# A change to a kernel

A Trainium2 kernel in raw Bass. Each change is traced through the code before it is run; then its result is given, and at the end why.

## The inputs

From the reference program:

~~~python
D_MODEL = 1024
BATCH = 1
SEQ = 256
DEPTH = 2
CHUNK = 64
Q_BLOCK = 128
NORM_EPS = 1e-6
NEG_INF = -1e30
N_EVEN = (DEPTH + 1) // 2
N_ODD = DEPTH // 2
RWKV_HEAD_DIM = 64
RWKV_WIDTH = D_MODEL // 2
RWKV_HEADS = RWKV_WIDTH // RWKV_HEAD_DIM
DECAY_LORA = 64
ICLR_LORA = 64
GATE_LORA = 160
RWKV_GN_EPS = 1e-5 * RWKV_HEAD_DIM
RWKV_SPLITS = (RWKV_WIDTH, 2 * RWKV_WIDTH, 3 * RWKV_WIDTH,
               3 * RWKV_WIDTH + DECAY_LORA, 3 * RWKV_WIDTH + DECAY_LORA + ICLR_LORA)
RWKV_COLS = 3 * RWKV_WIDTH + DECAY_LORA + ICLR_LORA + GATE_LORA
S5_WIDTH = D_MODEL - RWKV_WIDTH
S5_GROUP = 16
S5_GROUPS = S5_WIDTH // S5_GROUP
S5_STATE = 64
S5_DT_MIN = 1e-3
S5_DT_MAX = 1e-1
IN_COLS = RWKV_COLS + S5_WIDTH
MIX_WIDTH = RWKV_WIDTH + S5_WIDTH
DIFF_HEAD_DIM = 64
DIFF_V_DIM = 2 * DIFF_HEAD_DIM
DIFF_HEADS = D_MODEL // DIFF_V_DIM
DIFF_WIDTH = DIFF_HEADS * DIFF_V_DIM
MEM_LEN = 256
MEM_HEADS = 4
MEM_HEAD_DIM = D_MODEL // MEM_HEADS
D_FF = 2816
N_EXPERTS = 8
TOP_K = 2
def setup_inputs(seed=0):
    out = dict(first_inputs(seed))
    for name, value in second_inputs(seed + 1).items():
        if name != "x":
            out[name + "_2"] = value
    return out
def setup_inputs(seed=0):
    import zlib
    import numpy as np
    out = dict(_drawn_inputs(seed))
    spreads = {}
    factors = {'norm_xattn': 4.277,
     'norm_mem': 3.4,
     'xa_q_gain': 3.645,
     'xa_k_gain': 3.684,
     'rw_k_k': 7.463,
     's5_lam_re': 200.0,
     's5_b_glu': 2.719,
     'da_lam_q1': 25.817,
     'q_norm_2': 3.664,
     'conv_b_2': 5.832,
     'da_q_gain': 4.366,
     'da_k_gain': 4.727,
     'da_lam_k2': 4.632,
     'da_sub_gain': 4.121,
     'moe_b_router': 16.68}
    for name, (base, spread) in spreads.items():
        noise = np.random.default_rng([zlib.crc32(name.encode()), seed]).standard_normal(out[name].shape)
        drawn = base * np.exp(spread * noise) if base else spread * noise
        out[name] = jnp.asarray(drawn.astype(out[name].dtype))
    for name, factor in factors.items():
        out[name] = (out[name] * factor).astype(out[name].dtype)
    return out
~~~

## The kernel

This version passes the check below. Parts that the changes do not touch are left out, as marked.

~~~python
from contextlib import ExitStack
import numpy as np
import concourse.bass as bass
from concourse import mybir
F32 = mybir.dt.float32
F32R = mybir.dt.float32r
ALU = mybir.AluOpType
ACT = mybir.ActivationFunctionType
AX_X = mybir.AxisListType.X
P = 128
T = 256
TT = T // P
# ... lines 13 to 80 left out
        self.sem, self.base, self.total = sem, 0, 0
# ... lines 82 to 84 left out
    def at(self, n):
        return self.base + n
class Chunk:
    def __init__(self, slot, use, src, dst, pos):
        self.slot, self.use, self.src, self.dst, self.pos = slot, use, src, dst, pos
        self.release = None
def build(nc, ins, out, stop):
    with ExitStack() as ctx:
# ... lines 93 to 112 left out
        both = ctx.enter_context(nc.psum_tensor("bank01", [P, 2, 512], F32))
        bank = [both[:, 0], both[:, 1]]
        next_two = ctx.enter_context(nc.psum_tensor("bank23", [P, 2, 512], F32))
# ... lines 116 to 189 left out
        act_own, dve_own = sig("act_own"), sig("dve_own")
# ... lines 191 to 195 left out
        at = [0]
# ... lines 197 to 230 left out
        at[0] = 2 * P
# ... lines 232 to 455 left out
                    for q in range(2):
                        carry_lo(dve, 2 * b + q, gain, False)
                weights.lower(dve, used_up[3])
            @block.scalar
            def _(act):
                for b in range(4):
                    if b < 3 and used_up[b] is not None:
                        weights.upper(act, used_up[b])
                    act.wait_ge(h_new.sem, h_new.at(b + 1))
                    for q in range(2):
                        carry_hi(act, 2 * b + q, gain, False)
                    for q in range(2):
                        carry_square(act, 2 * b + q)
                weights.upper(act, used_up[3])
            gather_squares()
        def tiles_of(chunks, widths=None):
            return [(c, a, min(P, c.dst.shape[2] - a)) for c in chunks for a in range(0, c.dst.shape[2], P)]
        EARLY = 5
        def attend(items, last, on=None, meanwhile=None, left=None):
            rebase()
            mark = used[0]
            C = len(items[0]["comps"])
            D_, S_ = (3, 4) if C == 1 else (2, 3)
            shifted, p, pt = take(D_, C, T), take(4, C, T), take(3, 2, P)
            small = take(4, 8)
            if on is not None:
                o_sq, o_log, o_root = x_sq, x_log, x_root
            scored, soft_in, raised, weighed = sig("scored"), sig("soft_in"), sig("raised"), sig("weighed")
            turned, moved, mixed, stored = sig("turned"), sig("moved"), sig("mixed"), sig("out_copied")
            o_squared, o_summed, o_rooted, o_normed = (sig(n) for n in ("squared", "summed", "rooted", "normed"))
            o_hi, o_lo = sig("parts_hi"), sig("parts_lo")
            N = len(items)
            tail = 0 if on is None else 6
            tiles_before = tile_no[0]
            def head(i, lag):
                hd, odd = divmod(i - lag, 2)
                return hd if on is not None and not odd and 0 <= hd < N // 2 else None
            def scores(i):
                return bank[i % S_][:, 0:C * T].rearrange("p (a b) -> p a b", a=C)
            @block.tensor
            def _(pe):
                for i in range(N + 3 + tail):
                    if i < S_ and tiles_before:
                        own = tiles_before - (tiles_before - 1 - i) % 4
                        pe.wait_ge(evicted.sem, own if i < S_ - 1 else tiles_before)
                    if i < N:
                        nk = items[i]["nk"]
                        if "ready" in items[i]:
                            pe.wait_ge(*items[i]["ready"])
                        if i >= S_:
                            pe.wait_ge(soft_in.sem, soft_in.at(C * (i - S_ + 1)))
                        for c in range(C):
                            prods = items[i]["comps"][c][0]
                            for n, (l, r) in enumerate(prods):
                                mm = pe.matmul(scores(i)[:, c, 0:nk], l, r, start=n == 0, stop=n == len(prods) - 1)
                        mm.then_inc(scored.sem, scored.tick())
                    if 2 <= i < N + 2:
                        j = i - 2
                        pe.wait_ge(weighed.sem, weighed.at(j + 1))
                        if j >= 2:
                            pe.wait_ge(moved.sem, moved.at(j - 1))
                        for kt in range(items[j]["nk"] // P):
                            mm = pe.transpose(bank[4 + j % 2][:, kt * P:(kt + 1) * P],
                                              p[:, j % 4, 0, kt * P:(kt + 1) * P], ident[:])
                        mm.then_inc(turned.sem, turned.tick())
                    if 3 <= i < N + 3:
                        j = i - 3
                        kts = items[j]["nk"] // P
                        pe.wait_ge(moved.sem, moved.at(j + 1))
                        if on is None and j >= 2:
                            pe.wait_ge(stored.sem, stored.at(j - 1))
                        if on is not None and j >= 4 and j % 2 == 0:
                            pe.wait_ge(stored.sem, stored.at(j // 2 - 1))
                        base, rows, vals, _ = items[j]["out"]
                        b, at_ = (bank[6 + j % 2], 0) if on is None else (bank[6 + j // 2 % 2], j % 2 * P)
                        for m, val in enumerate(vals):
                            for kt in range(kts):
                                mm = pe.matmul(b[base:base + rows, at_ + m * P:at_ + (m + 1) * P], val(kt),
                                               pt[:, j % 3, kt], start=kt == 0, stop=kt == kts - 1)
                        mm.then_inc(mixed.sem, mixed.tick())
# ... lines 536 to 541 stand in the diff
                            meanwhile(pe, (o_lo.sem, o_lo.base), range(EARLY - 1) if hd < N // 2 - 1 else (EARLY - 1,))
            if on is not None:
                @block.gpsimd
                def _(pool):
                    for hd in range(N // 2):
                        pool.wait_ge(o_hi.sem, o_hi.at(hd + 1))
                        pool.tensor_tensor(o_parts[:, 1, hd], on[:, hd % 4], o_parts[:, 0, hd].bitcast(F32), ALU.subtract)\
                            .then_inc(o_lo.sem, o_lo.tick())
            @block.vector
            def _(dve):
                for i in range(N + 4 + tail):
                    if i < N:
                        nk = items[i]["nk"]
                        dve.wait_ge(scored.sem, scored.at(i + 1))
                        for c in range(C):
                            if i >= D_:
                                dve.wait_ge(raised.sem, raised.at(C * (i - D_) + c + 1))
                            dve.tensor_tensor_reduce(out=shifted[:, i % D_, c, 0:nk], in0=scores(i)[:, c, 0:nk],
                                                     in1=items[i]["comps"][c][1], scale=-items[i]["scale"],
                                                     scalar=3e38, op0=ALU.add, op1=ALU.min,
                                                     accum_out=small[:, i % 4, 4 * c:4 * c + 1])\
                               .then_inc(soft_in.sem, soft_in.tick())
                    if 1 <= i <= N:
                        j = i - 1
                        nk = items[j]["nk"]
                        sm = small[:, j % 4]
                        dve.wait_ge(raised.sem, raised.at(C * (j + 1)))
                        by_comp = sm[:, 0:4 * C].rearrange("p (c k) -> p c k", c=C)
                        ordered(dve, dve_own, dve.reciprocal(by_comp[:, :, 3], by_comp[:, :, 2]))
                        if C == 2:
                            ordered(dve, dve_own, dve.tensor_scalar(p[:, j % 4, 1, 0:nk], p[:, j % 4, 1, 0:nk], sm[:, 7:8],
                                                                    misc[:, NLAM:NLAM + 1], ALU.mult, ALU.mult))
                            dve.scalar_tensor_tensor(out=p[:, j % 4, 0, 0:nk], in0=p[:, j % 4, 0, 0:nk],
                                                     scalar=sm[:, 3:4], in1=p[:, j % 4, 1, 0:nk], op0=ALU.mult,
                                                     op1=ALU.add).then_inc(weighed.sem, weighed.tick())
                        else:
                            dve.tensor_scalar(p[:, j % 4, 0, 0:nk], p[:, j % 4, 0, 0:nk], sm[:, 3:4], None, ALU.mult)\
                               .then_inc(weighed.sem, weighed.tick())
                    if i == 2 and left is not None:
                        weights.lower(dve, left)
                    if on is None and 4 <= i < N + 4:
                        j = i - 4
                        base, rows, vals, dst = items[j]["out"]
                        dve.wait_ge(mixed.sem, mixed.at(j + 1))
                        src = bank[6 + j % 2][base:base + rows, 0:len(vals) * P].rearrange("p (a b) -> p a b", b=P)
                        ordered(dve, dve_own, dve.tensor_copy(dst[0], src))
                        dve.tensor_tensor(dst[1], src, dst[0].bitcast(F32), ALU.subtract).then_inc(stored.sem, stored.tick())
                    hd = head(i, 8)
                    if hd is not None:
                        dve.wait_ge(o_rooted.sem, o_rooted.at(hd + 1))
                        dve.scalar_tensor_tensor(out=on[:, hd % 4], in0=on[:, hd % 4], scalar=misc[:, 8:9], in1=o_root,
                                                 op0=ALU.mult, op1=ALU.mult).then_inc(o_normed.sem, o_normed.tick())
                weights.lower(dve, last)
            @block.scalar
            def _(act):
                for i in range(N + 2 + tail):
                    if i < N:
                        nk = items[i]["nk"]
                        for c in range(C):
                            act.wait_ge(soft_in.sem, soft_in.at(C * i + c + 1))
                            if i >= 4:
                                act.wait_ge(turned.sem, turned.at(i - 3))
                            sm = small[:, i % 4, 4 * c:4 * c + 4]
                            act.activation(p[:, i % 4, c, 0:nk], shifted[:, i % D_, c, 0:nk], ACT.Exp, bias=sm[:, 0:1],
                                           scale=-1.0, accum_out=sm[:, 2:3]).then_inc(raised.sem, raised.tick())
                    if 2 <= i < N + 2:
                        j = i - 2
                        nk = items[j]["nk"]
                        act.wait_ge(turned.sem, turned.at(j + 1))
                        if j >= 3:
                            act.wait_ge(mixed.sem, mixed.at(j - 2))
# ... lines 613 to 619 stand in the diff
                           .then_inc(o_squared.sem, o_squared.tick())
                        if hd >= 4:
                            act.wait_ge(o_lo.sem, o_lo.at(hd - 3))
                        act.activation(on[:, hd % 4], bank[6 + hd % 2][:, 0:T], ACT.Copy).then_inc(stored.sem, stored.tick())
                    hd = head(i, 8)
                    if hd is not None:
                        act.wait_ge(o_normed.sem, o_normed.at(hd + 1))
                        act.activation(o_parts[:, 0, hd], on[:, hd % 4], ACT.Copy).then_inc(o_hi.sem, o_hi.tick())
                    hd = head(i, 7)
                    if hd is not None:
                        act.wait_ge(o_summed.sem, o_summed.at(hd + 1))
                        ordered(act, act_own, act.activation(o_log, bank[3][:, 0:T], ACT.Ln, scale=1.0 / P,
                                                             bias=misc[:, EPS_COL:EPS_COL + 1]))
                        act.activation(o_root, o_log, ACT.Exp, scale=-0.5).then_inc(o_rooted.sem, o_rooted.tick())
                weights.upper(act, last)
            release(mark)
            return (stored.sem, stored.base) if on is None else (o_lo.sem, o_lo.base)
        def cross_attention(l, plan_, memory=None):
            rebase()
            release(2 * DT * T if memory else 0)
            q, no_bias = take(DT, T), take(T)
            if memory:
                k, v = memory
            else:
                k, v = take(DT, T), take(TT, D)
                xm = take_parts("memory_parts", 2, DT, T)
            if memory:
                buckets, table, future, vec_ = take(384), take(6), take(384), take(384)
                consts_in, boarded = sig("consts_in"), sig("bias_boarded")
                load_const(buckets[0:32], "c_buckets")
                load_const(table[0:32], "rel_bias_2")
                load_const(future[0:6], "c_future")
            assert used[0] <= NORM_AT
            release(OP_AT)
            sq, log, root = take(DT, T), take(T), take(4, T)
            heads = [[2 * i, 2 * i + 1] for i in range(4)]
            G = 4 if memory else 8
            N = 2 * G + (0 if memory else 4)
            first, marks = tile_no[0], []
            squared, summed, rooted, normed = sig("squared"), sig("summed"), sig("rooted"), sig("normed")
            m_hi, m_lo, cleared = sig("parts_hi"), sig("parts_lo"), sig("cleared")
            PAIRED = 3 if memory else 8
            MEMORY_AT = {} if memory else {0: (0, 1), 1: (2, 3), 2: (4,), 3: (5,), 4: (6, 7)}
            ready = x_ready()
            def pair_at(n):
                return (0,) if n == 4 else ((n - 3) // 2,) if n % 2 and 1 <= (n - 3) // 2 < G - 1 else None
            def chunk_of(n):
                return (plan_["q"] if n < 8 else plan_["k"] - 4) + n // 2 if n < 16 else plan_["v"] + n - 16
            def vector_of(n):
                return q[:, n] if n < 8 else k[:, n - 8]
            def gain(n):
                return colv("xa_q_gain" if n < 8 else "xa_k_gain", 1, 2 * l + n % 2)
            @block.gpsimd
            def _(pool):
                pool.memset(no_bias, 0.0).then_inc(cleared.sem, cleared.tick())
                for g in range(PAIRED):
                    pool.wait_ge(squared.sem, squared.at(2 * g + 2))
                    a, b = sq[:, 2 * g % 8], sq[:, (2 * g + 1) % 8]
                    pool.tensor_tensor(a, a, b, ALU.add).then_inc(x_gathered.sem, x_gathered.tick())
            @block.tensor
            def _(pe):
                def sums(g):
                    if g < PAIRED:
                        pe.wait_ge(x_gathered.sem, x_gathered.at(g + 1))
                        mm = pe.matmul(bank[4 + g % 4][:, 0:T], ones[:], sq[:, 2 * g % 8], start=True, stop=True)
                    else:
                        for i in range(2):
                            pe.wait_ge(squared.sem, squared.at(2 * g + i + 1))
                            mm = pe.matmul(bank[4 + g % 4][:, 0:T], ones[:], sq[:, (2 * g + i) % 8], start=i == 0, stop=i == 1)
                    mm.then_inc(summed.sem, summed.tick())
                for n in range(N):
                    if n < 8:
                        marks.append(tile3(pe, chunk_of(n), n % 2 * P, x_parts, ready if n == 0 else None))
                    elif n < 16:
                        marks.append(tile3(pe, chunk_of(n), n % 2 * P, xm,
                                           (lambda i: (m_lo.sem, m_lo.at(i + 1))) if n == 8 else None))
                    else:
                        if n % 2 == 0:
                            banks = [None, None]
                        done = wide_rows(pe, chunk_of(n), n % 2, banks, xm)
# ... lines 700 to 802 left out
        def up_and_down(xp, acts, c0, free, ready, after=None, wide=False, begin=None, emptied=None,
                        by_token=None, halves_from=None):
# ... lines 805 to 3715 left out
~~~

## The check

Each version is built for the chip and then run in the instruction-level simulator with its race detector on. The run must end, and the outputs must be finite and agree with the reference within bounds. A version can fail by a data race, a semaphore race, a deadlock, NaN or inf, wrong values, a read of memory that it has not written, or a refusal by the build. The simulator fills memory that was never written with NaN and refuses most reads of bytes that still belong to an earlier tile.

## Change 1, to the kernel above

~~~diff
--- before.py
+++ after.py
@@ -536,6 +536,8 @@
                     hd = head(i, 7)
                     if hd is not None:
                         pe.wait_ge(o_squared.sem, o_squared.at(hd + 1))
+                        if hd:
+                            pe.wait_ge(o_rooted.sem, o_rooted.at(hd))
                         pe.matmul(bank[3][:, 0:T], ones[:], o_sq[:, hd % 2], start=True, stop=True)\
                           .then_inc(o_summed.sem, o_summed.tick())
                         if hd >= N // 2 - 2:
@@ -613,7 +615,7 @@
                         act.activation(pt[:, j % 3, 0:nk // P],
                                        bank[4 + j % 2][:, 0:nk].rearrange("p (a b) -> p a b", b=P),
                                        ACT.Copy).then_inc(moved.sem, moved.tick())
-                    hd = head(i, 6)
+                    hd = head(i, 5)
                     if hd is not None:
                         act.wait_ge(mixed.sem, mixed.at(2 * hd + 2))
                         act.activation(o_sq[:, hd % 2], bank[6 + hd % 2][:, 0:T], ACT.Square)\
~~~

### Trace

1. The diff, hunk by hunk.
- Tensor queue, `head(i, 7)`: for `hd` above 0, a wait on `o_rooted.at(hd)` is added before the ones-matmul into `bank[3]`.
- Scalar queue: `head(i, 6)` becomes `head(i, 5)`. The Square into `o_sq[:, hd % 2]`, the Copy into `on[:, hd % 4]` and both increments move one trip earlier, from i=6+2hd to i=5+2hd.

2. Trip numbers, taking N=16 (8 heads) as an example. Square of head h is now at scalar trip 5+2h: 5, 7, ..., 19. Ln/Exp of h stays at 7+2h (7 to 21), and the `o_parts` copy at 8+2h (8 to 22). The scalar loop ends at trip 23, so none is lost. In trip 5+2h the code order is now Square h, Copy h, then Ln/Exp of h-1. Previously Ln of h-1 preceded Square h by a whole trip.

3. Does `bank[3]` lose its write-after-read order? The matmul of h overwrites what Ln of h-1 reads. `pe.wait_ge(o_squared.sem, o_squared.at(hd + 1))` used to imply that Ln, since Square h came later on the scalar queue. Now Square h is issued first, so that implication is gone. The added `o_rooted.at(hd)` asks for h Exps, heads 0 to h-1. Each Exp follows its Ln through `ordered`, whose result `o_log` it reads. For h=1 the wait is for one Exp, that of head 0; for h=7, seven. Closed by the new wait.

4. Can Square h read its bank before it is filled? It waits `mixed.at(2 * hd + 2)`, items 0 to 2h+1. At h=0, trip 5, items 0 and 1 come from tensor trips 3 and 4. The completion wait itself is unchanged.

5. Can that earlier wait stall? At scalar trip 5, `turned.at(4)` has already been required, and tensor trip 5 supplies it after trip 4's mix. In the middle, h=3, trip 11: `mixed.at(8)` is from tensor trip 10, while `turned.at(10)` is from tensor trip 11. At h=7, trip 19, no turned wait remains; `mixed.at(16)` comes at tensor trip 18, which needs `moved.at(16)` from scalar trip 17. Tensor trip 17 first passes `stored.at(6)` (scalar trip 15) and head 5's sums. No cycle.

6. Can the new wait close a cycle? Tensor trip 7+2h waits for Exp h-1 in scalar trip 5+2h. That scalar trip needs `turned.at(4+2h)` from tensor trip 5+2h, soft_in of vector trip 5+2h, and `o_summed.at(h)` from tensor trip 5+2h. All are earlier. Vector trip 8+2h waits on Exp h of scalar trip 7+2h, which needs vector results only up to trip 7+2h. Every edge points back.

7. Is `o_sq[:, h % 2]` overwritten while the matmul of h-2 reads it? Ln of h-2 waits `o_summed.at(h-1)` at scalar trip 3+2h, before Square h at 5+2h on the same queue. For h=2: trip 7 before trip 9. Ordered.

8. Is `on[:, h % 4]` free? For h=4, trip 13, `o_lo.at(1)` covers pool's read of head 0; its `o_hi` came at scalar trip 8 after `o_normed`. For h=7, trip 19, `o_lo.at(4)` follows `o_hi` of head 3 at trip 14. Both sit behind the scalar queue.

9. `o_root`: Exp h at 7+2h still follows the `o_normed.at(h)` wait in trip 6+2h. The vector read of `on` for h still waits for Exp h, now two trips after its Copy; the Trainium skill calls ScalarE's queue strict FIFO.

10. Banks 6 and 7: the tensor engine refills head h's bank at item 2h+4 after `stored.at(h+1)`, incremented by the Copy behind the Square. `meanwhile` has its body left out; before its first call at h=6 the tensor queue has passed `moved.at(16)` in trip 18, `o_squared.at(7)` and now `o_rooted.at(6)`. Nothing earlier guaranteed there is dropped: Square 6 still follows trip 17's move.

11. Semaphores: `o_rooted` is raised here only by the scalar Exp, in order, and the new wait uses the phase base through `at`. A new waiter adds no increment.

12. Weighing: the riskiest access is the `bank[3]` overwrite against Ln of the previous head, and `pe.wait_ge(o_rooted.sem, o_rooted.at(hd))` closes it. No fault was found in the printed lines; a pass is forecast.

Verdict before the run: it passes the check (chance of passing: 91 in 100).

### Result

The version passed the check. It also gave the right result on a Trainium2 chip.

## Why change 1 passed

A near version failed with a data race:

~~~text
PsumBankConflict: PSUM bank conflict (core 0): PE WRITE(bank23) and the earlier Activation READ(bank23) both use PSUM bank 3, partitions 0-31, and nothing orders them: the earlier instruction is Activation instruction #530 and engine PE is only synchronized with Activation instructions through #528.
Prior Instruction I-7300 : ACT Activation wait:S[summed]>=23 out=[dt.float32@scratch_set+11832:[[33600, 128], [1, 256]]] in=[dt.float32@bank23_set+512:[[1024, 128], [1, 256]], dt.float32@misc_set:[[16, 128], [1, 1]], 0.0078125, 0] func=ActivationFunctionType.Ln  update:S[act_own]++1
[cut]
~~~

From that version to this one:

~~~diff
--- before.py
+++ after.py
@@ -537,4 +537,6 @@
                     if hd is not None:
                         pe.wait_ge(o_squared.sem, o_squared.at(hd + 1))
+                        if hd:
+                            pe.wait_ge(o_rooted.sem, o_rooted.at(hd))
                         pe.matmul(bank[3][:, 0:T], ones[:], o_sq[:, hd % 2], start=True, stop=True)\
                           .then_inc(o_summed.sem, o_summed.tick())
~~~

The change moves Square of head h from scalar trip 6+2h to 5+2h, the trip that also holds Ln of head h-1, and Square is issued first. `o_squared.at(hd + 1)` therefore no longer implies that Ln of the previous head has finished reading `bank[3][:, 0:T]`, which the next ones-matmul overwrites. In the earlier kernel that Ln stood a whole trip, 5+2h against 6+2h, ahead of Square, so `o_squared` covered it.

The line that keeps the order is `pe.wait_ge(o_rooted.sem, o_rooted.at(hd))`: Exp of head h-1 reads `o_log`, which Ln writes, and is placed after it through `ordered`. `if hd:` skips only the first head, which has no previous Ln in this phase.

The near version lacks exactly these two lines. Its message names a PE write and an Activation Ln read of PSUM bank 3, Activation instruction #530, with PE synchronized only through #528. That gap fits Square, Copy, Ln as three consecutive scalar instructions. The rule is in the message: same bank and partitions, unordered. The PSUM skill page likewise says two engines on one bank and quadrant must be kept apart by semaphore. The near version on a chip: not run.

The added wait closes no cycle: tensor trip 7+2h waits on scalar trip 5+2h, which needs tensor and vector work only up to trip 5+2h.

The trace in hindsight. The forecast was right. Step 3 decided it: it found that `o_squared` had lost the implication and that `o_rooted.at(hd)` restores it, and the near version's message confirms that pair. Recounted: Square at 5+2h, Ln at 7+2h; `o_sq` reuse for h=2 at trips 7 and 9; `on` reuse for h=7 at trip 19 after `o_hi` at trip 14; bank refill at item 2h+4 after `stored.at(h+1)`. Step 3 relied on `ordered`, and step 10 on `meanwhile`, whose bodies are left out; N=16 in step 2 was an example. The passing result settles these for the simulator's runs, and the chip gave the right result on its run.

To carry over. When an instruction that signals another engine is moved earlier in its queue, list the accesses it used to follow and check that each one the waiter relied on, such as a PSUM read before an overwrite, is still covered by a wait.
